# A change to a kernel

A Trainium2 kernel in raw Bass. Each change is traced through the code before it is run; then its result is given, and at the end why.

## The inputs

From the reference program:

~~~python
D_MODEL = 1024
BATCH = 1
SEQ = 256
DEPTH = 1
N_META = 16
CONV_WIDTH = 3
D_CONV = D_MODEL
CONV_GROUPS = 16
SB_HEAD_DIM = 64
SB_HEADS = 16
D_ATTN = SB_HEADS * SB_HEAD_DIM
N_BRANCH = 2
D_IN = 3 * D_CONV + 3 * D_ATTN + N_BRANCH * D_MODEL
D_FF = 2816
Q_BLOCK = 128
RMS_EPS = 1e-6
DEPTH_2 = 2
SSD_WIDTH = D_MODEL
SSD_HEAD_DIM = 64
SSD_HEADS = SSD_WIDTH // SSD_HEAD_DIM
SSD_GROUPS = 2
SSD_HEADS_PER_GROUP = SSD_HEADS // SSD_GROUPS
SSD_STATE = 64
SSD_CONV = 4
SSD_CHUNK = 128
SSD_CONV_DIM = SSD_WIDTH + 2 * SSD_GROUPS * SSD_STATE
GLA_HEADS = 8
GLA_VALUE_WIDTH = D_MODEL
GLA_KEY_WIDTH = D_MODEL // 2
GLA_HEAD_K = GLA_KEY_WIDTH // GLA_HEADS
GLA_HEAD_V = GLA_VALUE_WIDTH // GLA_HEADS
GLA_GATE_RANK = 16
GLA_GATE_NORMALIZER = 16.0
GLA_CHUNK = 64
EVEN_SPLITS = (SSD_WIDTH, SSD_CONV_DIM, SSD_HEADS, GLA_KEY_WIDTH, GLA_KEY_WIDTH, GLA_VALUE_WIDTH, GLA_GATE_RANK, GLA_VALUE_WIDTH)
EVEN_IN_WIDTH = sum(EVEN_SPLITS)
MOBA_HEADS = 16
MOBA_HEAD_DIM = 64
def setup_inputs(seed=0):
    out = dict(first_inputs(seed))
    for name, value in second_inputs(seed + 1).items():
        if name != "x":
            out[name + "_2"] = value
    return out
def setup_inputs(seed=0):
    import zlib
    import numpy as np
    out = dict(_drawn_inputs(seed))
    spreads = {}
    factors = {'b_gate': 7.532,
     'even_norm_2': 3.858,
     'even_conv_b_2': 6.131,
     'even_ssd_norm_2': 7.505,
     'even_gate_b_2': 5.795,
     'even_gla_norm_2': 8.0,
     'odd_norm_2': 8.0,
     'final_norm_2': 20.306,
     'even_d_skip_2': 22.345}
    for name, (base, spread) in spreads.items():
        noise = np.random.default_rng([zlib.crc32(name.encode()), seed]).standard_normal(out[name].shape)
        drawn = base * np.exp(spread * noise) if base else spread * noise
        out[name] = jnp.asarray(drawn.astype(out[name].dtype))
    for name, factor in factors.items():
        out[name] = (out[name] * factor).astype(out[name].dtype)
    return out
~~~

## The kernel

This version passes the check below. Parts that the changes do not touch are left out, as marked.

~~~python
from contextlib import ExitStack
import numpy as np
import concourse.bass as bass
from concourse import mybir
F32 = mybir.dt.float32
F32R = mybir.dt.float32r
I32 = mybir.dt.int32
ALU = mybir.AluOpType
ACT = mybir.ActivationFunctionType
AX_X = mybir.AxisListType.X
P = 128
D = 1024
KT = D // P
META = 16
L = 256
T = META + L
# ... lines 17 to 27 left out
CC = 256 + 128
# ... lines 29 to 88 left out
BPC = 8
CW = BPC * P
# ... lines 91 to 97 left out
NBLOCKS, NOUTS = _b, _o
NCHUNKS = NBLOCKS // BPC
assert NCHUNKS * BPC == NBLOCKS
# ... lines 101 to 104 left out
for _name, _n in (("g_pre_mix", 8), ("g_post_mix", 8), ("g_pre_ffn", 8), ("g_post_ffn", 8), ("even_norm", 8),
# ... lines 106 to 110 left out
RAW = 4
RING = 4
# ... lines 113 to 120 left out
def build(nc, xT, params, weights, masks, gate_w2, out, scratch):
    with ExitStack() as ctx:
# ... lines 123 to 125 left out
        def S(name):
            if name not in sems:
                sems[name] = ctx.enter_context(nc.semaphore(name))
            return sems[name]
        raw = sb("raw_weights", RAW * CW)
        whi = sb("weights_hi", RING * CW, F32R)
        wlo = sb("weights_lo", RING * CW, F32R)
        xhi_t = sb("x_hi", KT * T, F32R)
# ... lines 134 to 150 left out
        xhi, xlo, H = v3(xhi_t[:], KT), v3(xlo_t[:], KT), v3(h_t[:], KT)
# ... lines 152 to 255 left out
        mo = A9(2, L)
        fin = arena[:, 0:2 * KT * P].rearrange("p (c a b) -> p c a b", c=2, a=KT)
        SSB = 7
        def bank(n):
            return ps[:, n, :]
        def low_bank(i):
            return bank((4, 6)[i // 2])[:, L * (i % 2):L * (i % 2) + L]
        block = ctx.enter_context(nc.Block())
        class Steps:
            def __init__(self, eng, own):
                self.eng, self.own, self.n, self.last = eng, own, {}, None
            def sig(self, ins, name, k=1):
                ins.then_inc(S(name), k)
                self.n[name] = self.n.get(name, 0) + k
                self.last = (name, self.n[name])
                return ins
            def step(self, ins):
                return self.sig(ins, self.own)
            def settle(self):
                if self.last:
                    self.eng.wait_ge(S(self.last[0]), self.last[1])
        def need(eng, name, n):
            if n > 0:
                eng.wait_ge(S(name), n)
        freed = {}
        parts = 0
        for s_, i_, b_, n_ in STREAM:
            f = FIRST_BLOCK[s_, i_]
            for j in range(len(b_)):
                if (f + j) % BPC == BPC - 1:
                    if j == len(b_) - 1:
                        freed[(f + j) // BPC] = ("out_ready", FIRST_OUT[s_, i_] + n_)
                    elif n_ > 1:
                        parts += 1
                        freed[(f + j) // BPC] = ("chunk_read", parts)
                    else:
                        parts += 1
                        freed[(f + j) // BPC] = ("chunk_read", parts)
        def chunk_of(tile):
            f = FIRST_BLOCK[tile]
            return [c for c in range(f // BPC, (f + BLOCKS_OF[tile]) // BPC + 1)
                    if f <= c * BPC + BPC - 1 < f + BLOCKS_OF[tile]]
        taken = {}
        cnt = {}
        for s_, i_, b_, n_ in STREAM:
            name = {"v": "v_scaled", "gc": "gate_raw", "ga": "gate_raw", "pc": "conv_merged", "pa": "att_merged", "wo": "mout_ready",
                    "fd": "mout_ready", "fu": "u_ready", "fg": "ffn_y", "es": "small_ready", "ez": "z_half",
                    "eg": "z_half", "ev": "v_taken", "eb": "conv_in",
                    "ec": "conv_in", "ex": "conv_in", "eo1": "eo1_taken", "eo2": "h_ready", "mo": "h_ready", "mz": "mz_half"}.get(s_, "out_taken")
            for o in range(n_):
                if name == "h_ready" and s_ == "eo2" and i_ == 0:
                    cnt[name] = 2 * KT
                cnt[name] = cnt.get(name, 0) + 1
                taken[FIRST_OUT[s_, i_] + o] = (name, cnt[name])
        HALF = {t: n for n, t in enumerate((s_, i_) for s_, i_, b_, n_ in STREAM if s_ in ("eb", "ec", "ex", "ez", "eg"))}
        CONVS = [t for t in HALF if t[0] in ("eb", "ec", "ex")]
        K_TAKEN = [taken[FIRST_OUT["ek", p]][1] for p in range(4)]
        STORES = ((0, 0, 2), (0, 2, 5), (0, 5, KT), (1, 0, 4), (1, 4, KT))
        @block.sync
        def _(sp_):
            half = CW // 2
# ... lines 317 to 328 stand in the diff
                    sp_.dma_start(msk[:, EARLY_MASKS:MASK_COLS], masks[:, EARLY_MASKS:MASK_COLS]).then_inc(
                        S("load_late_masks"), 16)
                if c >= RAW:
                    sp_.wait_ge(S("lo_ready"), c - RAW + 1)
                s = c % RAW
                sp_.dma_start(raw[:, s * CW:(s + 1) * CW], weights[c]).then_inc(S(f"raw{s}"), 16)
            for n in (0, 2, 4):
                c, i0, i1 = STORES[n]
                sp_.wait_ge(S("final"), n + 1)
                sp_.dma_start(out[c, :, i0:i1, :], fin[:, c, i0:i1, :]).then_inc(S("stored"), 16)
            sp_.wait_ge(S("stored"), 16 * len(STORES))
        @block.gpsimd
        def _(pool):
            g = Steps(pool, "pool_step")
            g.sig(nc.gpsimd.memset(aw[:, 0, 0:L], 1.0), "zeroed")
            g.sig(nc.gpsimd.memset(keysT[:, :, T:3 * P], 0.0), "zeroed")
            g.sig(nc.gpsimd.memset(vals[:, 2, :], 0.0), "zeroed")
            g.sig(nc.gpsimd.memset(vturn[:, :, T:3 * P], 0.0), "zeroed")
            def add_squares(base, t0, count=KT - 1):
                for i in range(1, count):
                    pool.wait_ge(S("sq_ready"), base + i + 1)
                    g.settle()
                    ins = nc.gpsimd.tensor_tensor(sq[:, 0, t0:T], sq[:, 0, t0:T], sq[:, i, t0:T], ALU.add)
                    g.sig(ins, "sq_summed") if i == count - 1 else g.step(ins)
            add_squares(KT, TA)
            def ffn_scale(i):
                pool.wait_ge(S("gelu_ready"), i + 1)
                g.settle()
                g.sig(nc.gpsimd.tensor_tensor(fgl[:, i % 2, :], fgl[:, i % 2, :], rinv[:, META:T], ALU.mult),
                      "gelu_scaled")
            def ffn_low(i):
                pool.wait_ge(S("ffn_hi"), i + 1)
                g.settle()
                g.sig(nc.gpsimd.tensor_tensor(flo[:, i, :], fy[:, i % 2, :], fhi[:, i, :].bitcast(F32),
                                              ALU.subtract), "ffn_split")
            ffn_scale(0)
            ffn_scale(1)
            ffn_low(0)
            ffn_low(1)
            for i in range(2, FT):
                ffn_scale(i)
                if i > 2:
                    ffn_low(i - 1)
            ffn_low(FT - 1)
            for buf in (cT, scr2[:, :, 0:3], scans[:], qe, qg, sc):
                g.sig(nc.gpsimd.memset(buf, 0.0), "zeroed")
            add_squares(3 * KT, META)
            def ssd_weights(u):
                for h in (2 * u, 2 * u + 1):
                    pool.wait_ge(S("decay_exp"), h + 1)
                    g.settle()
                    g.sig(nc.gpsimd.tensor_tensor(dec[:, h % 4, :], dec[:, h % 4, :], cb[:, h // 8, :], ALU.mult),
                          "m_ready")
            def ssd_add(u):
                pool.wait_ge(S("sqy_ready"), u + 1)
                g.settle()
                g.sig(nc.gpsimd.tensor_tensor(sqacc, sqacc, sqy[:, u % 2, :], ALU.add), "sum_part")
            def gla_keys(p):
                k = p % 2
                pool.wait_ge(S("gla_exp"), p + 1)
                pool.wait_ge(S("out_taken"), K_TAKEN[p])
# ... lines 390 to 392 left out
            def gla_products(p):
# ... lines 394 to 397 left out
                for e in range(2):
                    rows = slice(64 * e, 64 * e + 64)
# ... lines 400 to 415 left out
            for p in range(4):
                if p:
                    ssd_weights(2 * p)
                else:
                    gla_args(0)
                if p:
                    gla_keys(p)
                else:
                    pool.wait_ge(S("gla_exp"), 1)
                gla_products(p)
                if p:
                    ssd_add(2 * p - 1)
                    ssd_weights(2 * p + 1)
                if p:
                    ssd_add(2 * p)
                if p < 3:
                    gla_args(p + 1)
            ssd_add(KT - 1)
            add_squares(5 * KT, META)
            add_squares(6 * KT, META)
        @block.scalar
        def _(act):
            a = Steps(act, "act_step")
            A = nc.scalar.activation
            def exp_and_ln():
                nc.scalar.preload_act_table_set("natural_log_exp_and_others")
            act.dma_start(prm[:], params).then_inc(S("load_params"), 16)
            exp_and_ln()
            nxt = [0]
            def split_hi():
                c = nxt[0]
                nxt[0] += 1
                if c >= NCHUNKS:
                    return
                act.wait_ge(S(f"raw{c % RAW}"), 16 * (c // RAW + 1))
                if c >= RING:
                    act.wait_ge(S(freed[c - RING][0]), freed[c - RING][1])
                    act.wait_ge(S("lo_ready"), c - RING + 1)
                s = c % RING
                a.sig(A(whi[:, s * CW:(s + 1) * CW], raw[:, (c % RAW) * CW:(c % RAW + 1) * CW], ACT.Copy), "hi_ready")
            def feed(tile):
                for _ in chunk_of(tile):
                    split_hi()
            def x_high_of(kt, gain, t0, base):
                act.wait_ge(S("h_ready"), base + kt + 1)
                a.sig(A(xhi[:, kt, t0:T], H[:, kt, t0:T], ACT.Copy, scale=pcol(gain, kt)), "x_hi")
                a.sig(A(sq[:, kt, t0:T], H[:, kt, t0:T], ACT.Square), "sq_ready")
            def x_high(gain, t0, base):
                for kt in range(KT):
                    x_high_of(kt, gain, t0, base)
            def inverse_rms(dst, width, total, nth, src=None, cols=None):
                act.wait_ge(S("sums_ready"), nth)
                src = bank(SSB)[:, 0:width] if src is None else src
                a.step(A(dst, src, ACT.Ln, scale=1.0 / total, bias=epsb))
                a.settle()
                a.sig(A(dst, dst, ACT.Exp, scale=-0.5), "rms_ready")
            epsb = mask("eps")
            one = mask("one")
            act.wait_ge(S("load_params"), 16)
            half = CW // 2
            def first_high(kt):
# ... lines 477 to 493 stand in the diff
            act.dma_start(gw2[:], gate_w2).then_inc(S("load_gate"), 16)
            for n in range(2):
                a.sig(A(sq[:, 4 * n:4 * n + 4, 0:T], H[:, 4 * n:4 * n + 4, 0:T], ACT.Square), "sq_ready", 4)
            feed(("k", 0))
            feed(("k", 1))
            act.wait_ge(S("load_masks"), 16)
            inverse_rms(rinv[:, 0:T], T, D, 1)
            for i in range(2, KT):
                feed(("k", i))
            def take_values_of(i):
                act.wait_ge(S("v_T"), i + 1)
                a.sig(A(vals[:, :, P * i:P * i + P], bank(4 + i % 2)[:, 0:3 * P].rearrange("p (t c) -> p t c", t=3),
                        ACT.Copy), "v_turned")
            for i in range(KT):
                feed(("v", i))
                if i:
                    take_values_of(i - 1)
            act.wait_ge(S("load_late_masks"), 16)
            a.sig(A(later, mask("neg_ones"), ACT.Copy), "neg_masks")
            a.sig(A(at_or_later, mask("neg_tri"), ACT.Copy), "neg_masks")
            def fail_high(p):
                for e in range(2):
                    act.wait_ge(S("f_ready"), 2 * p + e + 1)
                    a.sig(A(f_hi[:, e, :], fz[:, e, :], ACT.Copy), "f_hi")
            def softplus_part(p):
                act.wait_ge(S("z_ready"), p + 1)
                need(act, "f_ready", 2 * p)
                for e in range(2):
                    a.step(A(sp[:, e, :], bank(4 + e)[:, 0:ZC], ACT.Abs))
                for e in range(2):
                    act.wait_ge(S("act_step"), a.n["act_step"] - 1)
                    a.step(A(sp[:, e, :], sp[:, e, :], ACT.Exp, scale=-1.0))
                for e in range(2):
                    act.wait_ge(S("act_step"), a.n["act_step"] - 1 + e)
                    a.sig(A(sp[:, e, :], sp[:, e, :], ACT.Ln, bias=one), "sp_ready")
            def weights_of(p):
                need(act, "av_ready", p)
                for e in range(2):
                    act.wait_ge(S("loga_taken"), 2 * p + e + 1)
                    a.sig(A(aw[:, e, :], fz[:, e, :], ACT.Exp), "a_ready")
            def att_high(p):
                act.wait_ge(S("av_ready"), p + 1)
                a.sig(A(yhi[:, ATT, p, :], bank(6 + p % 2)[:, 0:NA], ACT.Copy), "att_hi")
            for p in range(KT):
                feed(("q", p))
                if p:
                    weights_of(p - 1)
                else:
                    take_values_of(KT - 1)
                feed(("c", p))
                softplus_part(p)
                feed(("h", p))
                fail_high(p)
                if p:
                    att_high(p - 1)
                feed(("b", p))
                act.wait_ge(S("conv_y"), p + 1)
                a.sig(A(yhi[:, CONV, p, :], bb[:, p % 2, :], ACT.Copy), "conv_hi")
            feed(("gc", 0))
            weights_of(KT - 1)
            for i in range(0, KT, 2):
# ... lines 555 to 564 left out
                for j in (i, i + 1):
                    feed(("pa", j))
                    act.wait_ge(S("merged_y"), j + 1)
                    a.sig(A(yhi[:, MERGED, j, :], mm1[:, j % 2, :], ACT.Copy), "merged_hi")
# ... lines 569 to 590 left out
            def ffn_tap(i):
                act.wait_ge(S("u_ready"), i + 1)
                a.sig(A(fcv[:, i % 2, :], fu[:, i % 2, 0:L], ACT.Copy, scale=pcol("conv_ffn", i)), "tap_ready")
# ... lines 594 to 597 left out
            def ffn_high(i):
                act.wait_ge(S("ffn_y"), i + 1)
                a.sig(A(fhi[:, i, :], fy[:, i % 2, :], ACT.Copy), "ffn_hi")
# ... lines 601 to 677 left out
            a.step(A(rcol[:, 0:1], bank(6)[:, 0:1], ACT.Copy))
            a.step(A(rcol[:, 1:2], bank(6)[:, P:P + 1], ACT.Copy))
            a.sig(A(tkc, bank(6)[:, 256:512].rearrange("p (a b) -> p a b", a=2), ACT.Copy), "tkc_ready")
# ... lines 681 to 683 left out
            def decays(u):
                act.wait_ge(S("spread"), 16 * (u + 1))
                need(act, "y_ready", u - 1)
                for h in (2 * u, 2 * u + 1):
                    for t in range(2):
                        w_ = slice(0, L) if t == 0 else slice(L, CC)
                        a.step(A(dec[:, h % 4, w_], bc[:, h % 2, P * t:L], ACT.Relu,
# ... lines 691 to 697 left out
            def take_values(p):
                need(act, "gla_o", p - 1)
                for o in range(2):
                    n = FIRST_OUT["ev", p] + o
                    act.wait_ge(S("out_ready"), n + 1)
                    a.sig(A(vb[:, p % 2, o, :], bank(BANK_OF[n])[:, 0:L], ACT.Copy, scale=rcol[:, o:o + 1]), "v_taken")
            def take_keys(p):
                act.wait_ge(S("klT_ready"), p + 1)
                need(act, "kv_ready", p - 1)
                a.sig(A(klt[:, p % 2].rearrange("p a b -> p (a b)"), bank(6)[:, 0:L], ACT.Copy), "klt_ready")
            def ssd_high(u):
                act.wait_ge(S("yz_ready"), u + 1)
                need(act, "sum_part", u - 2)
                a.sig(A(ehi[:, u, :], xs[:, u, :], ACT.Copy, scale=pcol("ssd_norm", u)), "ye_hi")
# ... lines 712 to 734 left out
            def gla_high(p):
                for h in (2 * p, 2 * p + 1):
                    act.wait_ge(S("gla_og"), h + 1)
                    a.sig(A(ehi[:, KT + h, :], gs[:, h % 4, :], ACT.Copy), "go_hi")
# ... lines 739 to 818 left out
            def prob_copy(j):
                act.wait_ge(S("p_T"), j + 1)
                need(act, "m_av", j)
                for e in range(2):
                    a.sig(A(prT[:, e, :], bank(4 + 2 * (j % 2) + e)[:, 0:CC], ACT.Copy), "p_taken")
            def m_high(j):
                act.wait_ge(S("mo_ready"), j + 1)
                a.sig(A(ehi[:, j, :], mo[:, j % 2, :], ACT.Copy), "mo_hi")
# ... lines 827 to 836 left out
                    j = i - MZ_LAG
                    feed(("mz", j))
                    act.wait_ge(S("mz_half"), j + 1)
                    a.sig(A(mzs[:, j % 4, :], mz[:, j % 2, :], ACT.Tanh), "mz_tanh")
            prob_copy(KT - 1)
            m_high(KT - 1)
            exp_and_ln()
            for i in range(KT - 1):
                feed(("mo", i))
                act.wait_ge(S("h_ready"), 3 * KT + i + 1)
                a.sig(A(sq[:, i, META:T], H[:, i, META:T], ACT.Square), "sq_ready")
                a.sig(A(fin[:, :, i, :], H[:, i, META:T].rearrange("p (c t) -> p c t", c=2), ACT.Copy,
                        scale=pcol("final_norm", i)), "gained")
            feed(("mo", KT - 1))
            for c in range(2):
                w_ = slice(META + P * c, META + P * c + P)
                act.wait_ge(S("h_ready"), 3 * KT + KT + c)
                a.sig(A(sq[:, KT - 1, w_], H[:, KT - 1, w_], ACT.Square), "sq_ready")
            for c in range(2):
                w_ = slice(META + P * c, META + P * c + P)
                a.sig(A(fin[:, c, KT - 1, :], H[:, KT - 1, w_], ACT.Copy, scale=pcol("final_norm", KT - 1)), "gained")
                inverse_rms(rinv[:, w_], P, D, 8 + c, bank((SSB, 6)[c])[:, 0:P])
            for n in (1, 3):
                c, i0, i1 = STORES[n]
                act.wait_ge(S("final"), n + 1)
                act.dma_start(out[c, :, i0:i1, :], fin[:, c, i0:i1, :]).then_inc(S("stored"), 16)
            act.wait_ge(S("stored"), 16 * len(STORES))
        @block.vector
        def _(dve):
            d = Steps(dve, "dve_step")
            V = nc.vector
            nxt = [0]
            TT, STT, TS = V.tensor_tensor, V.scalar_tensor_tensor, V.tensor_scalar
            def split_lo():
                c = nxt[0]
                nxt[0] += 1
                if c >= NCHUNKS:
                    return
                dve.wait_ge(S("hi_ready"), c + 1)
                s = c % RING
                d.sig(TT(wlo[:, s * CW:(s + 1) * CW], raw[:, (c % RAW) * CW:(c % RAW + 1) * CW],
                         whi[:, s * CW:(s + 1) * CW].bitcast(F32), ALU.subtract), "lo_ready")
            def feed(tile):
                for _ in chunk_of(tile):
                    split_lo()
            def result(tile, o=0, width=NA):
                n = FIRST_OUT[tile] + o
                dve.wait_ge(S("out_ready"), n + 1)
                return bank(BANK_OF[n])[:, 0:width]
            def x_low_of(kt, gain, t0, base):
                dve.wait_ge(S("x_hi"), base + kt + 1)
                d.sig(STT(out=xlo[:, kt, t0:T], in0=H[:, kt, t0:T], scalar=pcol(gain, kt),
                          in1=xhi[:, kt, t0:T].bitcast(F32), op0=ALU.mult, op1=ALU.subtract), "x_split")
            def x_low(gain, t0, base):
                for kt in range(KT):
                    x_low_of(kt, gain, t0, base)
            dve.wait_ge(S("load_params"), 16)
            half = CW // 2
            def half_low(c, n):
                dve.wait_ge(S("hi_ready" if n else "hi_half"), c + 1)
                w_ = slice(c * CW + n * half, c * CW + n * half + half)
# ... lines 898 to 910 stand in the diff
            def square_sum(base, t0):
                dve.wait_ge(S("sq_ready"), base + KT)
                d.step(TT(sq[:, 0:4, t0:T], sq[:, 0:4, t0:T], sq[:, 4:8, t0:T], ALU.add))
                d.settle()
                d.step(TT(sq[:, 0:2, t0:T], sq[:, 0:2, t0:T], sq[:, 2:4, t0:T], ALU.add))
                d.settle()
                d.sig(TT(sq[:, 0, t0:T], sq[:, 0, t0:T], sq[:, 1, t0:T], ALU.add), "sq_total")
            square_sum(0, 0)
            feed(("k", 0))
            feed(("k", 1))
            dve.wait_ge(S("rms_ready"), 1)
            for i in range(KT):
                r = result(("k", i), 0, T)
                d.sig(TT(keysT[:, i, 0:T], r, rinv[:, 0:T], ALU.mult), "out_taken")
                if i >= 2:
                    feed(("k", i))
            dve.wait_ge(S("zeroed"), 4)
            for i in range(KT):
                r = result(("v", i), 0, T)
                need(dve, "v_T", i - 1)
                d.sig(TT(vturn[:, i % 2, 0:T], r, rinv[:, 0:T], ALU.mult), "v_scaled")
                feed(("v", i))
            def two_edges(t, at):
                return t[:, at:at + 2 * NA].rearrange("p (s c) -> p s c", s=2)[:, :, 0:ZC - NA]
            def fail(h):
                dve.wait_ge(S("sp_ready"), h + 1)
                need(dve, "a_ready", h - 1)
                d.settle()
                d.step(STT(out=fz[:, h % 2, :], in0=bank(4 + h % 2)[:, 0:ZC], scalar=0.0, in1=sp[:, h % 2, :],
                           op0=ALU.max, op1=ALU.add))
                d.settle()
                edge = two_edges(arena, fz_at + (h % 2) * ZC)
                d.sig(TT(edge, edge, two_edges(msk, MASKS["stick"][0]), ALU.mult), "f_ready")
            def log_weight(h):
                dve.wait_ge(S("loga_ready"), h + 1)
                d.settle()
                d.sig(STT(out=fz[:, h % 2, :], in0=bank(4 + h % 2)[:, 0:ZC], scalar=0.0, in1=mask("stick_neg"),
                          op0=ALU.min, op1=ALU.add), "loga_taken")
            def fail_low(p):
                for e in range(2):
                    dve.wait_ge(S("f_hi"), 2 * p + e + 1)
                    d.sig(TT(f_lo[:, e, :], fz[:, e, :], f_hi[:, e, :].bitcast(F32), ALU.subtract), "f_lo")
            def att_low(p):
                dve.wait_ge(S("att_hi"), p + 1)
                d.sig(TT(ylo[:, ATT, p, :], bank(6 + p % 2)[:, 0:NA], yhi[:, ATT, p, :].bitcast(F32), ALU.subtract),
                      "att_split")
            def conv_low(p):
                dve.wait_ge(S("conv_hi"), p + 1)
                d.sig(TT(ylo[:, CONV, p, :], bb[:, p % 2, :], yhi[:, CONV, p, :].bitcast(F32), ALU.subtract),
                      "conv_split")
            dve.wait_ge(S("load_late_masks"), 16)
            for p in range(KT):
                r = result(("q", p), 0, NA)
                need(dve, "z_ready", p - 1)
                d.sig(STT(out=qpair[:, p % 2, TA:T], in0=r, scalar=0.125, in1=rinv[:, TA:T],
                          op0=ALU.mult, op1=ALU.mult), "out_taken")
                if p:
                    log_weight(2 * p - 2)
                    log_weight(2 * p - 1)
                    feed(("b", p - 1))
                feed(("q", p))
# ... lines 972 to 1048 left out
            def post_norm(nth, gain_post, gain_pre, base, t0):
                dve.wait_ge(S("rms_ready"), nth)
                d.settle()
                def low(kt):
                    dve.wait_ge(S("x_hi"), base + kt + 1)
# ... lines 1054 to 1140 left out
            def z_full(tile, dst, src=None, name="dve_step", rows=slice(0, P)):
# ... lines 1142 to 1218 left out
            def gla_norm(p):
                dve.wait_ge(S("gla_rms"), p + 1)
                for hh in range(2):
                    w_ = slice(L * hh, L * hh + L)
                    ins = STT(out=orv[:, w_], in0=bank(6)[:, w_], scalar=pcol("gla_norm"), in1=orv[:, w_],
# ... lines 1224 to 1237 left out
            for g_ in range(2):
                r = slice(64 * g_, 64 * g_ + 64)
# ... lines 1240 to 1340 left out
            residual("eo2", lambda kt: x_low_of(kt, "odd_norm", META, 3 * KT))
# ... lines 1342 to 1359 left out
            def scores_max(j):
                dve.wait_ge(S("s_ready"), j + 1)
                for h in (2 * j, 2 * j + 1):
                    s_, t_ = pr[:, h % 4, :], mst[:, h % 4, :]
                    b_ = bank(4 + 2 * (j % 2) + h % 2)
                    for t in range(2):
                        w_ = slice(0, P) if t == 0 else slice(P, CC)
                        ins = V.tensor_tensor_reduce(out=s_[:, w_], in0=b_[:, w_], in1=mask("causal_neg")[:, w_],
# ... lines 1368 to 1370 left out
            def normalise(j):
# ... lines 1372 to 1376 left out
                for h in (2 * j, 2 * j + 1):
                    s_, t_ = pr[:, h % 4, :], mst[:, h % 4, :]
                    for t in range(2):
                        w_ = slice(0, P) if t == 0 else slice(P, CC)
                        ins = TS(s_[:, w_], s_[:, w_], t_[:, 6 + t:7 + t], None, ALU.mult)
# ... lines 1382 to 1431 left out
            feed(("mo", KT - 1))
            r = result(("mo", KT - 1), 0, L)
            for c in range(2):
                w_ = slice(META + P * c, META + P * c + P)
                d.sig(TT(H[:, KT - 1, w_], r[:, P * c:P * c + P], H[:, KT - 1, w_], ALU.add), "h_ready")
            for n, (c, i0, i1) in enumerate(STORES):
                rc = rL[:, P * c:P * c + P].unsqueeze(1).to_broadcast([P, i1 - i0, P])
                dve.wait_ge(S("gained"), KT + c)
                dve.wait_ge(S("rms_ready"), 8 + c)
                d.sig(TT(fin[:, c, i0:i1, :], fin[:, c, i0:i1, :], rc, ALU.mult), "final")
        @block.tensor
        def _(pe):
            n_sig = {}
            mm, tr = nc.tensor.matmul, nc.tensor.transpose
            ident = mask("identity")
            ones = mask("ones")[:, 0:P]
            def bank_free(n):
                if EARLIER[n] is not None:
                    pe.wait_ge(S(taken[EARLIER[n]][0]), taken[EARLIER[n]][1])
            def project(tile, hi, lo, a, b, ready=None, toks=None):
                f, nb, no = FIRST_BLOCK[tile], BLOCKS_OF[tile], FIRST_OUT[tile]
                for o in range(OUTS_OF[tile]):
                    bank_free(no + o)
                step = 1 if toks is None else nb // KT
                for j in range(0, nb, step):
                    c, kt = (f + j) // BPC, j // step
                    at = (c % RING) * CW + ((f + j) % BPC) * P
                    if c < 2 and j == 0:
                        pe.wait_ge(S("lo_half"), c + 1)
                    elif c < 2 and j == BPC // 2:
                        pe.wait_ge(S("lo_ready"), c + 1)
                    elif (f + j) % BPC == 0 or j == 0:
                        pe.wait_ge(S("lo_ready"), c + 1)
                    if ready is not None:
                        ready(kt)
                    first, last = j == 0, j + step >= nb
                    outs = [None] if toks is None else toks
                    for o, tok in enumerate(outs):
                        for n, (w_, x_) in enumerate(((whi, hi), (whi, lo), (wlo, hi))):
                            wt = w_[:, at:at + step * P]
                            s0, s1 = first and n == 0, last and n == 2
                            if tok is None:
                                ins = mm(bank(BANK_OF[no])[:, 0:b - a], wt, x_[:, kt, a:b], start=s0, stop=s1)
                            else:
                                t0, t1 = tok
                                ins = mm(bank(BANK_OF[no + o])[0:t1 - t0, 0:step * P], x_[:, kt, t0:t1], wt,
                                         start=s0, stop=s1)
                        if last:
                            ins.then_inc(S("out_ready"), 1)
                    if (f + j + step) % BPC == 0 and not last:
                        ins.then_inc(S("chunk_read"), 1)
            def project_together(tiles, hi, lo, spans, ready_hi, ready_lo, after=None):
                for tile in tiles:
                    bank_free(FIRST_OUT[tile])
                for kt in range(KT):
                    ready_hi(kt)
                    for passes in (((whi, hi), (wlo, hi)), ((whi, lo),)):
                        if len(passes) == 1:
                            ready_lo(kt)
                        for tile, (a, b) in zip(tiles, spans):
                            f, no = FIRST_BLOCK[tile], FIRST_OUT[tile]
# ... lines 1493 to 1499 stand in the diff
                                         start=kt == 0 and n == 0 and len(passes) == 2,
                                         stop=kt == KT - 1 and len(passes) == 1)
                            if kt == KT - 1 and len(passes) == 1:
                                ins.then_inc(S("out_ready"), 1)
                    if after is not None:
                        after(kt)
            def total(nth, t0):
                pe.wait_ge(S("sq_total"), nth)
                mm(bank(SSB)[:, 0:T - t0], ones, sq[:, 0, t0:T], start=True, stop=True).then_inc(S("sums_ready"), 1)
            def out_sums(nth, base, t0):
                pe.wait_ge(S("sq_summed"), nth)
                mm(bank(SSB)[:, 0:T - t0], ones, sq[:, 0, t0:T], start=True, stop=False)
                pe.wait_ge(S("sq_ready"), base + KT)
                mm(bank(SSB)[:, 0:T - t0], ones, sq[:, KT - 1, t0:T], start=False, stop=True).then_inc(
                    S("sums_ready"), 1)
            def x_ready(base):
                return lambda kt: pe.wait_ge(S("x_split"), base + kt + 1)
            def rinv_by_token(starts, nth):
                pe.wait_ge(S("rms_ready"), nth)
                for n, (t0, t1) in enumerate(starts):
                    ins = tr(bank(6)[0:t1 - t0, P * n:P * n + P], rinv[:, t0:t1], ident)
                return ins
            toksL = [(META, META + P), (META + P, T)]
# ... lines 1523 to 1530 stand in the diff
            for i in range(3, KT):
                project(("k", i), xhi, xlo, 0, T)
            def turn_values(i):
                pe.wait_ge(S("v_scaled"), i + 1)
                need(pe, "v_turned", i - 1)
                for t in range(3):
                    ins = tr(bank(4 + i % 2)[:, P * t:P * t + P], vturn[:, i % 2, P * t:P * t + P], ident)
                ins.then_inc(S("v_T"), 1)
            for i in range(KT):
                project(("v", i), xhi, xlo, 0, T)
                if i:
                    turn_values(i - 1)
            def scores(p):
                pe.wait_ge(S("out_taken"), Q_TAKEN[p])
                need(pe, "loga_taken", 2 * p)
                for n, (c0, k0, t0) in enumerate(SEG):
                    for e in range(2):
                        rows = slice(64 * e, 64 * e + 64)
                        ins = mm(bank(4 + e)[:, c0:c0 + T - t0], keysT[rows, p, k0:k0 + P], qpair[rows, p % 2, t0:T],
                                 start=n == 0, stop=n == 2, skip_group_check=True)
                ins.then_inc(S("z_ready"), 1)
            def survive(p):
                pe.wait_ge(S("neg_masks"), 2)
                c1, c2 = SEG[1][0], SEG[2][0]
                for n, part in enumerate((f_hi, f_lo)):
                    for e in range(2):
                        pe.wait_ge(S("f_lo" if n else "f_hi"), 2 * p + e + 1)
                        zb, f_ = bank(4 + e), part[:, e, :]
                        at = (4 + e) * 512 + 256 - TA
                        both = ps[:].rearrange("p b c -> p (b c)")[:, at:at + 2 * (c1 + TA - 128)].rearrange(
                            "p (s c) -> p s c", s=2)[:, :, 0:ZC - c2]
                        mm(zb[:, 0:ZC], at_or_later, f_, start=False, stop=False, skip_group_check=True)
                        mm(zb[:, 128 - TA:NA], later, f_[:, c1:c2], start=False, stop=False, skip_group_check=True)
                        ins = mm(both, later, f_[:, c2:ZC].unsqueeze(1).to_broadcast([P, 2, ZC - c2]), start=False,
                                 stop=n == 1, skip_group_check=True)
                        if n == 1:
                            ins.then_inc(S("loga_ready"), 1)
            def attend(p):
                pe.wait_ge(S("a_ready"), 2 * p + 2)
                need(pe, "att_split", p - 1)
                for n, (c0, k0, t0) in enumerate(SEG):
                    for e in range(2):
                        rows = slice(64 * e, 64 * e + 64)
                        h = 2 * p + e
                        ins = mm(bank(6 + p % 2)[rows, t0 - TA:NA], vals[:, n, 64 * h:64 * h + 64],
                                 aw[:, e, c0:c0 + T - t0], start=n == 0, stop=n == 2, skip_group_check=True)
                ins.then_inc(S("av_ready"), 1)
            Q_TAKEN = [taken[FIRST_OUT["q", p]][1] for p in range(KT)]
            pe.wait_ge(S("zeroed"), 3)
            for p in range(KT):
                project(("q", p), xhi, xlo, TA, T)
                if p == 0:
                    turn_values(KT - 1)
                if p:
                    survive(p - 1)
                project(("c", p), xhi, xlo, TC, T)
                if p == 0:
                    pe.wait_ge(S("v_turned"), KT)
                scores(p)
                project(("h", p), xhi, xlo, TC, T)
# ... lines 1591 to 1616 left out
            project_together([("wo", i) for i in range(3)], yhi[:, MERGED], ylo[:, MERGED], [(0, NA)] * 3,
# ... lines 1618 to 1623 left out
            project_together([("fu", 0), ("fg", 0), ("fu", 1)], xhi, xlo, [(TA, T), (META, T), (TA, T)],
                             lambda kt: pe.wait_ge(S("x_hi"), KT + kt + 1), x_ready(KT))
# ... lines 1626 to 1634 left out
            project_together([("es", 0), ("eb", 0), ("ec", 0)], xhi, xlo, [(META, T)] * 3,
                             lambda kt: pe.wait_ge(S("x_hi"), 2 * KT + kt + 1), x_ready(2 * KT))
# ... lines 1637 to 1667 left out
            def ssd_heads(u):
                pe.wait_ge(S("xd_ready"), u + 1)
                for h in (2 * u, 2 * u + 1):
                    pe.wait_ge(S("m_ready"), h + 1)
                    rows = slice(64 * (h % 2), 64 * (h % 2) + 64)
# ... lines 1673 to 1693 left out
            def gla_kv(p):
# ... lines 1695 to 1697 left out
                for n in range(3):
                    rows = slice(64 * (n % 2), 64 * (n % 2) + 64)
# ... lines 1700 to 1763 left out
            project_together([("eo1", i) for i in range(3)], ehi, elo, [(0, L)] * 3,
# ... lines 1765 to 1774 left out
            project(("mk", 0), xhi, xlo, META, T, x_ready(3 * KT))
# ... lines 1776 to 1783 left out
            def m_scores(j):
                pe.wait_ge(S("out_taken"), MQ[j])
                need(pe, "mo_ready", j - 1)
                for t in range(2):
                    for e in range(2):
                        rows = slice(64 * e, 64 * e + 64)
# ... lines 1790 to 1799 left out
            def m_attend(j):
                pe.wait_ge(S("p_taken"), 2 * j + 2)
                b_ = bank(4 + 2 * (j % 2))
                for t, (c0, c1) in enumerate(((0, L), (L, CC))):
                    for e in range(2):
                        h, rows = 2 * j + e, slice(64 * e, 64 * e + 64)
# ... lines 1806 to 1825 left out
            project_together([("mo", i) for i in range(together)], ehi, elo, [(0, L)] * together,
# ... lines 1827 to 1869 left out
def kernel(**inputs):
# ... lines 1871 to 1879 left out
    weights = np.empty((NCHUNKS, P, CW), np.float32)
    b = 0
    for _, _, blocks, _ in STREAM:
        for name, kt, col in blocks:
            weights[b // BPC, :, (b % BPC) * P:(b % BPC) * P + P] = mats[name][kt * P:kt * P + P, col:col + P]
# ... lines 1885 to 1892 left out
    for name, key in (("g_pre_mix",) * 2, ("g_post_mix",) * 2, ("g_pre_ffn",) * 2, ("g_post_ffn",) * 2,
# ... lines 1894 to 1904 left out
    arrays = {"xT_in": xT, "params_in": prm, "weights_in": weights, "masks_in": mask_array(), "gate_w2_in": gw}
# ... lines 1906 to 1912 left out
~~~

## The check

Each version is built for the chip and then run in the instruction-level simulator with its race detector on. The run must end, and the outputs must be finite and agree with the reference within bounds. A version can fail by a data race, a semaphore race, a deadlock, NaN or inf, wrong values, a read of memory that it has not written, or a refusal by the build. The simulator fills memory that was never written with NaN and refuses most reads of bytes that still belong to an earlier tile.

## Change 1, to the kernel above

~~~diff
--- before.py
+++ after.py
@@ -317,12 +317,17 @@
             cuts = (0, 2 * T, 4 * T, KT * T)
             def load_x(n):
                 sp_.dma_start(h_t[:, cuts[n]:cuts[n + 1]], xT[:, cuts[n]:cuts[n + 1]]).then_inc(S(f"load_x{n}"), 16)
-            sp_.dma_start(raw[:, 0:half], weights[0, :, 0:half]).then_inc(S("load_half"), 16)
+            def load_half(c, n):
+                sp_.dma_start(raw[:, c * CW + n * half:c * CW + n * half + half],
+                              weights[c, :, n * half:n * half + half]).then_inc(S(f"raw{c}" if n else "load_half"), 16)
+            load_half(0, 0)
             load_x(0)
+            load_half(1, 0)
             load_x(1)
-            sp_.dma_start(raw[:, half:CW], weights[0, :, half:CW]).then_inc(S("raw0"), 16)
+            load_half(0, 1)
+            load_half(1, 1)
             load_x(2)
-            for c in range(1, NCHUNKS):
+            for c in range(2, NCHUNKS):
                 if c == RAW:
                     sp_.dma_start(msk[:, 0:EARLY_MASKS], masks[:, 0:EARLY_MASKS]).then_inc(S("load_masks"), 16)
                 if c == 2 * RAW:
@@ -477,17 +482,20 @@
                 if kt in (0, 2, 4):
                     act.wait_ge(S(f"load_x{kt // 2}"), 16)
                 a.sig(A(xhi[:, kt, 0:T], H[:, kt, 0:T], ACT.Copy, scale=pcol("g_pre_mix", kt)), "x_hi")
-            act.wait_ge(S("load_half"), 16)
-            a.sig(A(whi[:, 0:half], raw[:, 0:half], ACT.Copy), "hi_half")
-            for kt in range(4):
-                first_high(kt)
-            act.wait_ge(S("raw0"), 16)
-            a.sig(A(whi[:, half:CW], raw[:, half:CW], ACT.Copy), "hi_ready")
+            def half_high(c, n):
+                act.wait_ge(S(f"raw{c}" if n else "load_half"), 16 if n else 16 * (c + 1))
+                w_ = slice(c * CW + n * half, c * CW + n * half + half)
+                a.sig(A(whi[:, w_], raw[:, w_], ACT.Copy), "hi_ready" if n else "hi_half")
+            half_high(0, 0)
+            first_high(0)
+            first_high(1)
+            half_high(1, 0)
+            first_high(2)
+            first_high(3)
+            half_high(0, 1)
+            half_high(1, 1)
             for kt in range(4, KT):
                 first_high(kt)
-            act.wait_ge(S("raw1"), 16)
-            a.sig(A(whi[:, CW:CW + half], raw[:, CW:CW + half], ACT.Copy), "hi_half")
-            a.sig(A(whi[:, CW + half:2 * CW], raw[:, CW + half:2 * CW], ACT.Copy), "hi_ready")
             nxt[0] = 2
             for _ in range(RING - 2):
                 split_hi()
@@ -898,13 +906,15 @@
                 d.sig(TT(wlo[:, w_], raw[:, w_], whi[:, w_].bitcast(F32), ALU.subtract),
                       "lo_ready" if n else "lo_half")
             half_low(0, 0)
-            for kt in range(4):
+            for kt in range(2):
+                x_low_of(kt, "g_pre_mix", 0, 0)
+            half_low(1, 0)
+            for kt in range(2, 4):
                 x_low_of(kt, "g_pre_mix", 0, 0)
             half_low(0, 1)
+            half_low(1, 1)
             for kt in range(4, KT):
                 x_low_of(kt, "g_pre_mix", 0, 0)
-            half_low(1, 0)
-            half_low(1, 1)
             nxt[0] = 2
             for _ in range(RING - 2):
                 split_lo()
@@ -1493,7 +1503,9 @@
                             assert f % BPC == 0 and BLOCKS_OF[tile] == KT == BPC
                             c = f // BPC
                             at = (c % RING) * CW + kt * P
-                            if kt == 0 and len(passes) == 2:
+                            if c < 2 and kt == 0 and len(passes) == 2:
+                                pe.wait_ge(S("lo_half"), c + 1)
+                            elif kt == (BPC // 2 if c < 2 else 0) and len(passes) == 2:
                                 pe.wait_ge(S("lo_ready"), c + 1)
                             for n, (w_, x_) in enumerate(passes):
                                 ins = mm(bank(BANK_OF[no])[:, 0:b - a], w_[:, at:at + P], x_[:, kt, a:b],
@@ -1523,8 +1535,9 @@
             pe.wait_ge(S("zeroed"), 1)
             for _ in range(6):
                 mm(bank(6)[:, 0:L], aw[:, 0, 0:P], aw[:, 0, 0:L], start=True, stop=True)
-            project(("k", 0), xhi, xlo, 0, T, x_ready(0))
-            for i in range(1, 3):
+            project_together([("k", 0), ("k", 1)], xhi, xlo, [(0, T)] * 2, lambda kt: pe.wait_ge(S("x_hi"), kt + 1),
+                             x_ready(0))
+            for i in range(2, 3):
                 project(("k", i), xhi, xlo, 0, T)
             pe.wait_ge(S("load_masks"), 16)
             total(1, 0)
~~~

### Trace

1. Hunks in order.
 - Sync: `load_half(c, n)` loads four half chunks into `raw` slots 0 and 1. Both n=0 halves increment `load_half`; the n=1 halves increment `raw0` and `raw1`. The chunk loop now starts at 2.
 - Scalar: `half_high(c, n)` writes `whi` halves, signalling `hi_half` or `hi_ready`, interleaved with `first_high`.
 - Vector: the `half_low` calls and `x_low_of` are reordered; `wlo`, `lo_half`, `lo_ready`, `x_split`.
 - Tensor, `project_together`: chunks 0 and 1 wait on `lo_half` at kt 0 and on `lo_ready` at kt 4.
 - Tensor, start: ("k",0) and ("k",1) go through `project_together`; the following loop covers only i=2.

2. Sync addresses. CW = 8*128 = 1024 and half = 512. `load_half(0,0)` writes raw[0:512], (1,0) writes 1024:1536, (0,1) writes 512:1024, and (1,1) writes 1536:2048. The sources are `weights[c, :, n*512:n*512+512]`, so shapes match. The union is slots 0 and 1, the same bytes as the removed loads plus the old c=1 load. With `range(2, NCHUNKS)`, no chunk is loaded twice and none is missed.

3. Semaphores raw0 and raw1. Each receives 16 from its n=1 half. Chunk 4 then adds 16 to raw0, and `split_hi` for c=4 waits for 16*(4//4+1) = 32. Chunk 5 does the same on raw1. Could chunk 4's increment meet the first wait on raw0? Chunk 4 is issued only after `sp_.wait_ge(S("lo_ready"), 1)`, and lo_ready 1 follows hi_ready 1, which follows the scalar wait of 16 on raw0. That chain orders them, so these two semaphores hold.

4. Semaphore load_half. The increments are `.then_inc(S(f"raw{c}" if n else "load_half"), 16)`, so (0,0) and (1,0) both add 16 to one semaphore. Sync issues (0,0), load_x0, (1,0) with no wait among them, so both DMAs can be in flight together. The scalar side waits `16 if n else 16 * (c + 1)`: 16 for c=0 and 32 for c=1.
 Does 16 prove that raw[0:512] has landed? A DMA posts its 16 as separate engine increments. The Trainium skill's DMA page says that two in-flight DMAs sharing one semaphore can make the earlier threshold pass before the earlier one has fully landed, because the later one's early engine completions fill the count. It also says completion is not FIFO per issuing engine. For example, 12 engines finished with (0,0), and 4 of those finished with (1,0) as well, already give 16.
 Then `half_high(0, 0)` reads raw[0:512] while four engines' shares are still being written. Is there another wait in front of it? The earlier scalar wait printed is `load_params`, which says nothing of this data. Nothing printed closes the question. The wait of 32 for c=1 is sound, since 32 is the full total.

5. Was sharing present before this change? The removed lines had one DMA on `load_half`, with its single wait of 16. The x loads have `load_x0`, `load_x1` and `load_x2`, and the chunk ring has one semaphore per slot. `stored` is shared, but it is waited only at `16 * len(STORES)`, the full total. So the partial wait on a shared in-flight DMA semaphore is new here.

6. Scalar order. half_high(0,0) gives hi_half 1. first_high(0) waits load_x0; kt 0 and 1 lie in cuts 0 to 2*T. half_high(1,0) gives hi_half 2. first_high(2) waits load_x1 for kt 2 and 3. half_high(0,1) gives hi_ready 1 and half_high(1,1) gives hi_ready 2. first_high(4) waits load_x2 for kt 4 to 7. The sync queue issues all of those loads without waiting for compute, so no cycle arises here. `nxt[0] = 2` still matches hi_ready 3 for the next chunk.

7. Vector order. `half_low(0,0)` waits hi_half 1 and gives lo_half 1. x_low_of(0) and (1) wait x_hi 1 and 2. half_low(1,0) waits hi_half 2 and gives lo_half 2. x_low_of(2) and (3) wait x_hi 3 and 4. half_low(0,1) waits hi_ready 1 and gives lo_ready 1; half_low(1,1) waits hi_ready 2 and gives lo_ready 2. Then kt 4 to 7. This is the same relative sequence as on scalar, so neither engine waits for something placed behind its own wait.

8. Tensor, new call. The spans are (0,272) for both tiles, 272 fp32 columns, below the 512 of one bank. At kt=0 it waits x_hi 1. Tile k0 (chunk 0) waits lo_half 1 and k1 (chunk 1) waits lo_half 2. Since lo_half n follows hi_half n, `whi` is covered as well as `wlo`. Then x_split 1 precedes the `(whi, xlo)` pass. At kt=1 to 3 the weights sit at columns kt*128 up to 512, all in the first half. At kt=4 the branch `kt == (BPC // 2 if c < 2 else 0)` waits lo_ready 1 and then 2, and columns 512 to 1024 are ready. At kt=7 the stop flag comes on the last pass. The ready functions wait x_hi 8 and x_split 8. Chunks 2 and above keep the kt=0 wait on lo_ready.

9. Flags and counts. Start is set once per tile, at kt=0, n=0, in the two-pass group. If k0 and k1 shared a bank, the second start would clear the first's bits; the lines defining `BANK_OF` are left out. The printed `project_together` calls open three tiles at once, but that alone does not decide the k banks. At kt=7, out_ready rises for k0 and then for k1, giving 1 and 2; both `freed` and `result` expect that order. No chunk_read is due, because each tile's only chunk boundary is its last block. i=2 runs through `project` with chunk 2's lo_ready 3, and the following loop starts at 3, so every k tile is produced once.

10. Tensor waits removed with `project(("k",0), …, x_ready(0))`. The later k tiles read xhi and xlo with no `ready`. The new call ends by waiting x_split 8, which covers them.

11. Weighing. Addresses, counts, order and matmul flags close on the printed lines, with the bank map unseen. What stays open is the wait of 16 on `load_half`, which increments from two unordered DMAs can meet together. The read of raw[0:512] behind it is a data race as a consequence, but the mixed semaphore comes first, at the first weight split on scalar. Since the pattern is in the program on every schedule, the detector is expected to report it as a semaphore race. Finite wrong values would need an unlucky schedule and rank below.

Verdict before the run: it fails with a semaphore race (chance of passing: 8 in 100).

### Result

The version failed with a semaphore race.

~~~text
SemaphoreRace: Activation (I-919) waits for semaphore $100 load_half >= 16, which can be met by SP (I-52) (incremented it to 16) and also by SP (I-54) (incremented it to 32): on hardware the wait may pass after either.
~~~

## Trying a fix

Step 4 found this fault: I-52 and I-54 are `load_half(0, 0)` and `load_half(1, 0)`, both raising `load_half`, and I-919 is the wait of 16 in `half_high(0, 0)`. A repair must give each first half its own semaphore, waited at its full 16.

~~~diff
--- before.py
+++ after.py
@@ -320,5 +320,5 @@
             def load_half(c, n):
                 sp_.dma_start(raw[:, c * CW + n * half:c * CW + n * half + half],
-                              weights[c, :, n * half:n * half + half]).then_inc(S(f"raw{c}" if n else "load_half"), 16)
+                              weights[c, :, n * half:n * half + half]).then_inc(S(f"raw{c}" if n else f"load_half{c}"), 16)
             load_half(0, 0)
             load_x(0)
@@ -484,5 +484,5 @@
                 a.sig(A(xhi[:, kt, 0:T], H[:, kt, 0:T], ACT.Copy, scale=pcol("g_pre_mix", kt)), "x_hi")
             def half_high(c, n):
-                act.wait_ge(S(f"raw{c}" if n else "load_half"), 16 if n else 16 * (c + 1))
+                act.wait_ge(S(f"raw{c}" if n else f"load_half{c}"), 16)
                 w_ = slice(c * CW + n * half, c * CW + n * half + half)
                 a.sig(A(whi[:, w_], raw[:, w_], ACT.Copy), "hi_ready" if n else "hi_half")
~~~

`load_half0` and `load_half1` each receive 16 from a single DMA, so each wait of 16 can be met only by its own load. The waits on `raw0` and `raw1` stay at 16, ordered before the later increments through `lo_ready`. The program needs one semaphore more, which fits unless the kernel is already at its limit. The unseen bank map for the paired k tiles remains the larger risk, since the race may have hidden a fault there. Chance of passing: 86 in 100.

The patched version passed the check.

The pass confirms that one semaphore for each first half closes the reported race, and shows no fault behind it; the patched version was not run on a chip. The patch cures the fault: each wait of 16 now counts a single DMA. It adds no wait and gives up only one more semaphore, keeping the interleaved halves and the paired k tiles. The sentence before the patch that a repair must use two semaphores is too strict: a wait of 32 in front of `half_high(0, 0)`, or a wait of sync for `load_half` at 16 before it issues `load_half(1, 0)`, would also make the count sound, though each adds an order that the patch does not need. The printed lines show no second place to mend. No run tested the other hunks alone.

## Why change 1 failed

The deciding rule is in the Trainium skill's DMA page: where a wait asks for less than the total of the DMAs in flight on a semaphore, one semaphore per in-flight slot, not one per stream. Before the change a single DMA incremented `load_half`, so its wait asked for the full total. A chip would be exposed too: the page reports stale reads seen on trn2 with this pattern, and `half_high(0, 0)` could read `raw[:, 0:512]` before it lands. How often was not measured.

The trace in hindsight. The forecast was right, by the real cause. Steps 4 and 5 decided it, and both hold.

The patched version keeps everything else of change 1, so its pass settles in the simulator the doubt of step 9 about the banks of k0 and k1, which rested on left-out lines of `BANK_OF`, and bears out the order and count checks of steps 6 to 8. The data race that step 11 put behind the semaphore race has the same root; the patched version, with separate semaphores, does not have it.

To carry over. When a change adds a second DMA to a semaphore, look at each wait on it and at each increment that the wait does not count. Such an increment is safe if it is ordered after the wait, or after the increments that the wait counts. If it is ordered after neither, the wait does not show which transfer has landed.
